# A change to a kernel

A Trainium2 kernel in raw Bass for eight cores. Each change is traced through the code before it is run; then its result is given, and at the end why.

## The inputs

From the reference program:

~~~python
D_MODEL = 1024
BATCH = 1
SEQ = 2048
DEPTH = 1
CHUNK = 64
N_MIXERS = 4
EXPAND = 2
D_INNER = EXPAND * D_MODEL
EPS = 1e-6
CONV_K = 31
FOX_HEAD_DIM = 128
FOX_HEADS = D_INNER // FOX_HEAD_DIM
QUERY_BLOCK = 128
GLA_HEADS = 4
GLA_KEY_DIM = D_INNER // 2
GLA_DK = GLA_KEY_DIM // GLA_HEADS
GLA_DV = D_INNER // GLA_HEADS
GLA_GATE_RANK = 16
GLA_GATE_NORM = 16.0
LRU_CONV_K = 4
LRU_BLOCKS = 16
LRU_BLOCK_W = D_INNER // LRU_BLOCKS
LRU_C = 8.0
kernel_name = "hybrid_interleaved_conv_fox_gla_rglru"
_drawn_inputs = setup_inputs
def setup_inputs(seed: int = 0) -> dict:
    key = jax.random.key(seed)
    ks = iter(jax.random.split(key, 40))
    f32 = jnp.float32
    def nrm(shape, scale):
        return jax.random.normal(next(ks), shape, f32) * scale
    def gain(shape):
        return 1.0 + nrm(shape, 0.01)
    n0, n1, n2, n3 = _count(0), _count(1), _count(2), _count(3)
    E, D = D_INNER, D_MODEL
    a0 = jax.random.uniform(next(ks), (n3, E), f32, 0.9, 0.999)
    s = a0 ** (1.0 / LRU_C)
    lam = jnp.log(s) - jnp.log1p(-s)
    return {
        "x": nrm((BATCH, SEQ, D), 1.0),
        "norm_g": gain((DEPTH, D)),
        "final_g": gain((D,)),
        "conv_w_in": nrm((n0, D, 3 * E), D ** -0.5),
        "conv_w_dw": nrm((n0, CONV_K, E), CONV_K ** -0.5),
        "conv_b_dw": nrm((n0, E), 0.02),
        "conv_ln_g": gain((n0, E)),
        "conv_ln_b": nrm((n0, E), 0.02),
        "conv_w_out": nrm((n0, E, D), E ** -0.5),
        "fox_w_in": nrm((n1, D, 4 * E + FOX_HEADS), D ** -0.5),
        "fox_b_f": 2.0 + nrm((n1, FOX_HEADS), 0.5),
        "fox_w_out": nrm((n1, E, D), E ** -0.5),
        "gla_w_in": nrm((n2, D, 2 * GLA_KEY_DIM + 2 * E), D ** -0.5),
        "gla_w_g1": nrm((n2, D, GLA_GATE_RANK), D ** -0.5),
        "gla_w_g2": nrm((n2, GLA_GATE_RANK, GLA_KEY_DIM), GLA_GATE_RANK ** -0.5),
        "gla_b_g": nrm((n2, GLA_KEY_DIM), 0.02),
        "gla_gn_g": gain((n2, GLA_DV)),
        "gla_w_out": nrm((n2, E, D), E ** -0.5),
        "lru_w_in": nrm((n3, D, 2 * E), D ** -0.5),
        "lru_w_conv": nrm((n3, LRU_CONV_K, E), LRU_CONV_K ** -0.5),
        "lru_b_conv": nrm((n3, E), 0.02),
        "lru_w_a": nrm((n3, LRU_BLOCKS, LRU_BLOCK_W, LRU_BLOCK_W), LRU_BLOCK_W ** -0.5),
        "lru_b_a": nrm((n3, E), 0.02),
        "lru_w_x": nrm((n3, LRU_BLOCKS, LRU_BLOCK_W, LRU_BLOCK_W), LRU_BLOCK_W ** -0.5),
        "lru_b_x": nrm((n3, E), 0.02),
        "lru_lam": lam,
        "lru_w_out": nrm((n3, E, D), E ** -0.5),
    }
def setup_inputs(seed=0):
    import zlib
    import numpy as np
    out = dict(_drawn_inputs(seed))
    spreads = {}
    factors = {'norm_g': 24.663,
     'final_g': 200.0,
     'conv_b_dw': 46.43,
     'conv_ln_g': 200.0,
     'conv_ln_b': 129.333}
    for name, (base, spread) in spreads.items():
        noise = np.random.default_rng([zlib.crc32(name.encode()), seed]).standard_normal(out[name].shape)
        drawn = base * np.exp(spread * noise) if base else spread * noise
        out[name] = __import__('jax').numpy.asarray(drawn.astype(out[name].dtype))
    for name, factor in factors.items():
        out[name] = (out[name] * factor).astype(out[name].dtype)
    return out
~~~

## The kernel

This version passes the check below. Parts that the changes do not touch are left out, as marked.

~~~python
from contextlib import ExitStack
import concourse.bass as bass
from concourse import mybir
CORES = 8
P = 128
SEQ = 2048
D = 1024
E = 2048
TAPS = 31
EPS = 1e-6
BLOCKS = E // P
PAIRS = BLOCKS // 2
KD = D // P
TOK = SEQ // CORES
TILES = TOK // P
PAD = 32
T = PAD + TOK
FIRST = PAD - (TAPS - 1)
X_PIECES = 4
KX = KD // X_PIECES
XC = 96
X_COLS = T // XC
BANK = 512
PART_A, PART_B, PART_G = 0, 1, 2
GATES_AFTER_PAIR = (0, 1, 1, 1, 1, 1, 1, 1)
ACT_TAPS = (14,) * 8
DVE_TAPS = tuple(TAPS - taps for taps in ACT_TAPS)
ADDS = tuple(taps // 2 for taps in ACT_TAPS)
ACT_STEP, DVE_STEP = 3.7, 3.7
LOOK = 6
HEAD_SPLITS = 3
RAW, SPLIT, PROD, PACC, SQ, UBANKS = 10, 5, 3, 6, 3, 4
BY_BLOCK = (0,)
LO_BY_DMA_FROM = 2
SPLIT_B = (3, 5, 7, 9, 11, 13, 15)
LATE = 3
RSTD_AT = 1, 1
OUT_FIRST = 3
SHIFT_PAIRS = 1
CENTER_PAIRS = 2
MERGE_AT = 8
TOTAL_PAIRS = 7
TOTALS_AT = (12, 16, 20)
SQUARES_AT = (1, 3, 5)
Y_GROUPS = [(0, 1), (1, 2)] + [(c, c + 2) for c in range(2, BLOCKS, 2)]
LAST_K = 4
Y_LO_1 = 10
WARM = 9, 5, 5, 4, 1
X_BC_K = 4
def chunk_order():
    order, gates = [(PART_G, 0)], iter(range(1, BLOCKS))
    for p in range(PAIRS):
        for blk in (2 * p, 2 * p + 1):
            order += [(PART_B, blk), (PART_A, blk)]
        order += [(PART_G, next(gates)) for _ in range(GATES_AFTER_PAIR[p])]
    return order + [(PART_G, blk) for blk in gates]
ORDER = chunk_order()
N_IN = len(ORDER)
N_ALL = N_IN + BLOCKS
AT = {chunk: i for i, chunk in enumerate(ORDER)}
def is_full(i):
    if i >= N_IN:
        return False
    kind, blk = ORDER[i]
    return kind == PART_G or kind == PART_B and blk not in SPLIT_B
FULL = [is_full(i) for i in range(N_ALL)]
RAW_GATES = 1 + sum(GATES_AFTER_PAIR[:PAIRS - 1])
def nth_split(i):
    return i - sum(FULL[:i])
SPLIT_CHUNKS = [i for i in range(N_ALL) if not FULL[i]]
def lo_on_dve(i):
    return i >= N_IN or ORDER[i][0] == PART_B or ORDER[i][1] < LO_BY_DMA_FROM
def nth_lo(i):
    return sum(lo_on_dve(j) == lo_on_dve(i) for j in SPLIT_CHUNKS if j < i)
def lo_slot_use(i):
    n = nth_split(i)
    return sum(not lo_on_dve(j) and (nth_split(j) - n) % SPLIT == 0 for j in SPLIT_CHUNKS if j < i) + 1
LAST_SPLIT_IN = max(i for i in SPLIT_CHUNKS if i < N_IN)
def out_after_y(g):
    return [k for k in (2 * g, 2 * g + 1) if OUT_FIRST <= k < BLOCKS]
TAP, MERGE, CENTER, TOTAL_C, TOTAL_S = "tap", "merge", "center", "total_c", "total_s"
def totals_at(p, n):
    steps = []
    if p == CENTER_PAIRS + 1 and n in TOTALS_AT:
        steps.append((TOTAL_C, TOTALS_AT.index(n)))
    if p > CENTER_PAIRS + 1 and p - 1 < TOTAL_PAIRS and n == TOTALS_AT[0]:
        steps.append((TOTAL_C, p - 1))
    if p == CENTER_PAIRS + 2 and n in SQUARES_AT:
        steps.append((TOTAL_S, SQUARES_AT.index(n)))
    if p > CENTER_PAIRS + 2 and p - 2 < TOTAL_PAIRS and n == SQUARES_AT[0]:
        steps.append((TOTAL_S, p - 2))
    return [(what, q, 0, side) for what, q in steps for side in range(2)]
def couples_of(p):
    if p in BY_BLOCK:
        return [(j, s) for s in range(2) for j in range(ADDS[p])]
    return [(j, s) for j in range(ADDS[p]) for s in range(2)]
def adds_of(p):
    if p in BY_BLOCK:
        return [(j, s) for s in range(2) for j in range(1, ADDS[p] + 1)]
    return [(j, 1) for j in range(1, ADDS[p] + 1)]
def add_side(p, s):
    return s if p in BY_BLOCK else 1
COUPLES = [(p, j, s) for p in range(PAIRS) for j, s in couples_of(p)]
COUPLE_AT = {couple: n for n, couple in enumerate(COUPLES)}
ADD_ORDER = [(p, j, s) for p in range(PAIRS) for j, s in adds_of(p)]
ADD_AT = {add: n for n, add in enumerate(ADD_ORDER)}
FILLS = [(p, j, s) for p, j, s in ADD_ORDER if j < ADDS[p]]
FILL_AT = {fill: n for n, fill in enumerate(FILLS)}
def conv_order():
    order = []
    for p in range(PAIRS):
        for n in range(2 * DVE_TAPS[p]):
            order.append((TAP, p, n // 2, n % 2))
            order += totals_at(p, n)
            if p and n == MERGE_AT:
                order += [(MERGE, p - 1, 0, side) for side in range(2)]
            if p == CENTER_PAIRS and n > MERGE_AT and (n - MERGE_AT) % 3 == 0 and (n - MERGE_AT) // 3 <= CENTER_PAIRS:
                order.append((CENTER, (n - MERGE_AT) // 3 - 1, 0, 0))
    return order + [(TOTAL_S, q, 0, side) for q in range(PAIRS - 2, TOTAL_PAIRS) for side in range(2)]
CONV = conv_order()
LAST_MERGES = [(MERGE, PAIRS - 1, 0, side) for side in range(2)]
TAPS_AND_MERGES = len(CONV)
CONV += LAST_MERGES
CONV_AT = {step: n for n, step in enumerate(CONV)}
def paced(count, budget, ready, fixed, cost):
    done, until, left = 0, [], 0.0
    for step in range(N_IN):
        left = min(left, 0.0) + budget - fixed(step)
        while done < count and left > 0 and ready(done) <= step:
            done, left = done + 1, left - cost
        until.append(done)
    return until
def split_next(step):
    return not FULL[step + LOOK] and lo_on_dve(step + LOOK)
def act_ready(n):
    p, _, s = COUPLES[n // 2]
    return AT[PART_A, 2 * p + add_side(p, s)] + (1 if p in (0, PAIRS - 1) else 2)
ACT_UNTIL = paced(2 * len(COUPLES), ACT_STEP, act_ready,
                  lambda i: 0.95 * (not FULL[i + LOOK]) * (1 if lo_on_dve(i + LOOK) else 2) + 0.28 * (ORDER[i][0] != PART_A), 0.41)
def adds_ready(products):
    done = 0
    while done < len(ADD_ORDER):
        p, j, side = ADD_ORDER[done]
        if 2 * COUPLE_AT[p, min(j, ADDS[p] - 1), side] + 2 > products:
            break
        done += 1
    return done
def dve_ready(n):
    what, p, _, _ = CONV[n]
    if what == MERGE:
        return next((i + 2 for i in range(N_IN) if ACT_UNTIL[i] >= 2 * COUPLE_AT[p, ADDS[p] - 1, 1] + 2), N_IN)
    return AT[PART_A, 2 * p + 1] + 1
DVE_UNTIL = paced(TAPS_AND_MERGES, DVE_STEP, dve_ready,
                  lambda i: 1.14 * split_next(i) + 0.37 * (ORDER[i][0] == PART_A), 0.40)
def step_of(n):
    return next((i for i in range(N_IN) if DVE_UNTIL[i] > n), N_IN)
def centered_at(p):
    return CONV_AT[(CENTER, p, 0, 0) if p < CENTER_PAIRS else (MERGE, p, 0, 1)]
SHIFT_STEP = step_of(CONV_AT[MERGE, SHIFT_PAIRS - 1, 0, 1]) + 1
SQUARE_STEP = [max(step_of(centered_at(p)) + 1, step_of(centered_at(0)) + 1 + p) for p in range(PAIRS)]
assert all(FULL[N_IN - LATE:N_IN]) and all(N_IN + k in SPLIT_CHUNKS for k in range(BLOCKS))
assert SHIFT_STEP + 2 <= step_of(CONV_AT[TAP, CENTER_PAIRS, 0, 0]) < N_IN
def conv_block_kernel(nc, xT, x_rows, ident_in, vec_in, w_dw, final_g, w_in, w_out, out):
    f32, f32r = mybir.dt.float32, mybir.dt.float32r
    ALU, ACT = mybir.AluOpType, mybir.ActivationFunctionType
    ctx = ExitStack()
    with ctx:
        base = 16512
        used = [base]
        def place(name, cols, dtype, at=None):
            if at is None:
                at = used[0]
                used[0] = at + 4 * cols
            return nc.alloc_sbuf_tensor_at(name, [P, cols], dtype, offset=at)
# ... lines 175 to 179 left out
        w_raw = place("w_raw", RAW * D, f32)
        w_hi = place("w_hi", SPLIT * D, f32r)
        w_lo = place("w_lo", SPLIT * D, f32r)
# ... lines 183 to 209 left out
        y_lo_2 = place("y_lo_2", (BLOCKS - Y_LO_1) * TOK, f32r, act_at)
        assert BLOCKS + Y_LO_1 <= 3 * KD * T // TOK and (BLOCKS - Y_LO_1) * TOK <= KD * T
        rows = place("rows", TILES * D, f32, v_at)
        fin_g = place("fin_g", D, f32, v_at + 4 * TILES * D)
        sq = place("sq", SQ * 2 * TOK, f32)
        var_bc = place("var_bc", TOK, f32)
        assert used[0] <= 229344, used[0]
# ... lines 217 to 220 left out
        u = [ctx.enter_context(nc.psum_tensor(f"u{n}", [P, BANK], f32)) for n in range(UBANKS)]
        acc = [ctx.enter_context(nc.psum_tensor(f"acc{n}", [P, BANK], f32)) for n in range(2)]
        bc_ps = ctx.enter_context(nc.psum_tensor("bc_ps", [P, BANK], f32))
        col_ps = ctx.enter_context(nc.psum_tensor("col_ps", [P, BANK], f32))
        shift, mean_bc, sq_bc = col_ps[:, 0:TOK], bc_ps[:, 0:TOK], bc_ps[:, TOK:2 * TOK]
        def part(t, n, size):
            return t[:, n * size:(n + 1) * size]
        def hk(t, k, lo=FIRST):
            return t[:, k * T + lo:(k + 1) * T]
        def stationary(t, i, k):
            at = (nth_split(i) % SPLIT) * D + k * P
            return t[:, at:at + P]
        def tap(c, k):
            return v[:, c * T + FIRST + k:c * T + FIRST + k + TOK]
        def weight(c, k):
            return wdw[:, c * TAPS + k:c * TAPS + k + 1]
        def blocks_in(t, g):
            lo, hi = Y_GROUPS[g]
            return t[:, lo * TOK:hi * TOK]
        def y_lo(lo, hi):
            if hi <= Y_LO_1:
                return y_lo_1[:, lo * TOK:hi * TOK]
            return y_lo_2[:, (lo - Y_LO_1) * TOK:(hi - Y_LO_1) * TOK]
        def blocks_of(t):
            return t.rearrange("p (c t) -> p c t", t=TOK)
        def over(ps, n):
            return ps.unsqueeze(1).broadcast_to([P, n, TOK])
        def sem(name):
            return ctx.enter_context(nc.semaphore(name))
        vec_in_sem, ident_loaded, wdw_in, fin_in = sem("vec_in"), sem("ident_in"), sem("wdw_in"), sem("fin_in")
        x_in = [sem(f"x_in{n}") for n in range(X_PIECES)]
        w_in_sem = [sem(f"w_in{n}") for n in range(RAW)]
        rows_in, rows_out = [sem(f"rows_in{n}") for n in range(TILES)], sem("rows_out")
        const_set, x_squared, x_added, x_folded = sem("const_set"), sem("x_squared"), sem("x_added"), sem("x_folded")
        x_col = sem("x_col")
        x_eps_set, x_rstd, x_diag, x_bc = sem("x_eps_set"), sem("x_rstd"), sem("x_diag"), sem("x_bc")
        x_gained, h_set, h_hi_set, h_lo_set = sem("x_gained"), sem("h_set"), sem("h_hi_set"), sem("h_lo_set")
        hi_set, neg_set, lo_set, mm_done = sem("hi_set"), sem("neg_set"), sem("lo_set"), sem("mm_done")
        lo_added = [sem(f"lo_added{n}") for n in range(SPLIT)]
        sig_ready, v_ready, gate_ready, raw_silu = sem("sig_ready"), sem("v_ready"), sem("gate_ready"), sem("raw_silu")
        first_gate = sem("first_gate")
        prod_ready, pool_added, tap_done = sem("prod_ready"), sem("pool_added"), sem("tap_done")
        conv_done, shift_bc, shift_set, centered = sem("conv_done"), sem("shift_bc"), sem("shift_set"), sem("centered")
        squared, sums_done, mean_sq = sem("squared"), sem("sums_done"), sem("mean_sq")
        total_c_set, total_s_set = sem("total_c_set"), sem("total_s_set")
        var_set, var_col = sem("var_set"), sem("var_col")
        v_eps_set, v_rstd, v_diag, v_bc = sem("v_eps_set"), sem("v_rstd"), sem("v_diag"), sem("v_bc")
        mean_off, scaled, swished, gated = sem("mean_off"), sem("scaled"), sem("swished"), sem("gated")
        y_hi_set, y_lo_set, out_done = sem("y_hi_set"), sem("y_lo_set"), sem("out_done")
        fin_scaled, summed, row_sq = sem("fin_scaled"), sem("summed"), sem("row_sq")
        row_eps_set, row_rstd, row_done = sem("row_eps_set"), sem("row_rstd"), sem("row_done")
        def wait_loaded(eng, i):
            eng.wait_ge(w_in_sem[i % RAW], 16 * (i // RAW + 1))
        def wait_lo(eng, i):
            if lo_on_dve(i):
                eng.wait_ge(lo_set, nth_lo(i) + 1)
            else:
                eng.wait_ge(lo_added[nth_split(i) % SPLIT], 16 * lo_slot_use(i))
        def wait_used(eng, i):
            eng.wait_ge(mm_done, i + 1)
        def wait_drained(eng, i):
            kind, blk = ORDER[i]
            eng.wait_ge({PART_A: v_ready, PART_B: sig_ready, PART_G: gate_ready}[kind], blk + 1)
        def free_split_slot(eng, i):
            n = nth_split(i)
            if n >= SPLIT:
                wait_used(eng, SPLIT_CHUNKS[n - SPLIT])
        def adds_through(p, j, side):
            return ADD_AT[p, j, side] + 1
        def taps_through(p, j, side):
            return 2 * sum(DVE_TAPS[:p]) + 2 * j + side + 1
        def wait_centered(eng, p):
            if p < CENTER_PAIRS:
                eng.wait_ge(centered, p + 1)
            else:
                eng.wait_ge(conv_done, 2 * p + 2)
        def source(i):
            if i < N_IN:
                kind, blk = ORDER[i]
                return w_in[kind * BLOCKS + blk]
            return w_out[i - N_IN]
        def wait_raw_free(eng, i):
            if FULL[i]:
                wait_used(eng, i)
            elif lo_on_dve(i):
                eng.wait_ge(lo_set, nth_lo(i) + 1)
            else:
                eng.wait_ge(neg_set, nth_lo(i) + 1)
        block = ctx.enter_context(nc.Block())
        @block.sync
        def _(sp):
            def load_w(i):
                if i >= RAW:
                    wait_raw_free(sp, i - RAW)
                sp.dma_start(part(w_raw, i % RAW, D), source(i)).then_inc(w_in_sem[i % RAW], 16)
            sp.dma_start(vec[:, :], vec_in).then_inc(vec_in_sem, 16)
            for n in range(X_PIECES):
                sp.dma_start(part(x_sb, n, KX * T), xT[n]).then_inc(x_in[n], 16)
            load_w(0)
            sp.dma_start(ident[:, :], ident_in).then_inc(ident_loaded, 16)
            load_w(1)
            sp.dma_start(wdw[:, :], w_dw).then_inc(wdw_in, 16)
            for i in range(2, N_ALL - LAST_K):
                load_w(i)
            sp.wait_ge(conv_done, BLOCKS)
            sp.dma_start(fin_g[:, :], final_g.partition_broadcast(P)).then_inc(fin_in, 16)
            for t in range(TILES):
                sp.dma_start(part(rows, t, D), x_rows[t * P:(t + 1) * P, :]).then_inc(rows_in[t], 16)
            for i in range(N_ALL - LAST_K, N_ALL):
                load_w(i)
            for t in range(TILES):
                for b in range(2):
                    sp.wait_ge(row_done, 2 * t + b + 1)
                    sp.dma_start(out[t * P:(t + 1) * P, b * BANK:(b + 1) * BANK],
                                 part(rows, 2 * t + b, BANK)).then_inc(rows_out, 16)
            sp.wait_ge(rows_out, 2 * TILES * 16)
        @block.scalar
        def _(act):
            def make_hi(i):
                if FULL[i]:
                    return
                wait_loaded(act, i)
                free_split_slot(act, i)
                nc.scalar.activation(part(w_hi, nth_split(i) % SPLIT, D), part(w_raw, i % RAW, D), ACT.Copy)\
                  .then_inc(hi_set, 1)
                if not lo_on_dve(i):
                    nc.scalar.activation(part(w_lo, nth_split(i) % SPLIT, D), part(w_raw, i % RAW, D), ACT.Copy,
                                         scale=-1.0).then_inc(neg_set, 1)
            def drain(i):
                kind, blk = ORDER[i]
                if kind == PART_A:
                    return
                act.wait_ge(mm_done, i + 1)
                if kind == PART_B:
                    if blk >= 2:
                        act.wait_ge(v_ready, blk - 1)
                    nc.scalar.activation(part(sig, blk % 2, T)[:, FIRST:T], u[i % UBANKS][:, FIRST:T], ACT.Sigmoid)\
                      .then_inc(sig_ready, 1)
                else:
                    nc.scalar.activation(part(gate, blk, TOK), u[i % UBANKS][:, 0:TOK],
                                         ACT.Copy if blk < RAW_GATES else ACT.Silu).then_inc(gate_ready, 1)
            def products(lo, hi):
                for r in range(lo, hi):
# ... lines 364 to 366 left out
                    if k == 0:
                        act.wait_ge(v_ready, c + 1)
                        if c >= PACC:
                            act.wait_ge(conv_done, c - PACC + 1)
                    if j == 0:
                        dst = part(pacc, c % PACC, 2 * TOK)
                    else:
                        fill = FILL_AT[p, j, add_side(p, s)]
                        if side == 0 and fill >= PROD and (p in BY_BLOCK or s == 0):
                            act.wait_ge(pool_added, adds_through(*FILLS[fill - PROD]))
                        dst = part(prod, 2 * (fill % PROD) + s, 2 * TOK)
                    dst = dst[:, side * TOK:(side + 1) * TOK]
# ... lines 379 to 381 left out
                    else:
                        nc.scalar.activation(dst, tap(c, k), ACT.Copy, scale=weight(c, k)).then_inc(prod_ready, 1)
            def square(p):
                wait_centered(act, p)
                if p >= SQ:
                    act.wait_ge(total_s_set, 2 * (p - SQ + 1))
                nc.scalar.activation(part(sq, p % SQ, 2 * TOK), part(conv, p, 2 * TOK), ACT.Square).then_inc(squared, 1)
            for n in range(X_PIECES):
                act.wait_ge(x_in[n], 16)
                nc.scalar.activation(part(x_sq, n, KX * T), part(x_sb, n, KX * T), ACT.Square).then_inc(x_squared, 1)
            for i in range(HEAD_SPLITS):
                make_hi(i)
            for n in range(X_PIECES):
                act.wait_ge(h_set, n + 1)
                nc.scalar.activation(part(h_hi, n, KX * T), part(h, n, KX * T), ACT.Copy).then_inc(h_hi_set, 1)
            for i in range(HEAD_SPLITS, LOOK):
                make_hi(i)
            act.wait_ge(wdw_in, 16)
            for i in range(N_IN - LATE):
                if i:
# ... lines 402 to 405 left out
                if i == SHIFT_STEP + 1:
                    act.wait_ge(shift_bc, 1)
                    nc.scalar.activation(shift, bc_ps[:, 0:TOK], ACT.Copy).then_inc(shift_set, 1)
                for p in range(PAIRS):
                    if SQUARE_STEP[p] == i:
# ... lines 411 to 416 left out
            make_hi(N_IN + 1)
            act.wait_ge(sums_done, 1)
            nc.scalar.activation(msq[:, :], bc_ps[:, 0:TOK], ACT.Square).then_inc(mean_sq, 1)
            act.wait_ge(gate_ready, RAW_GATES)
            act.wait_ge(first_gate, 1)
            nc.scalar.activation(gate[:, 0:RAW_GATES * TOK], gate[:, 0:RAW_GATES * TOK], ACT.Silu).then_inc(raw_silu, 1)
            act.wait_ge(var_col, TILES)
            act.wait_ge(v_rstd, 1)
            for t in range(TILES):
                nc.scalar.activation(diag[:, t * P:(t + 1) * P], ident[:, :], ACT.Copy, scale=v_r[:, t:t + 1])\
# ... lines 427 to 429 left out
            def swish(g):
                act.wait_ge(scaled, g + 1)
                for c in range(*Y_GROUPS[g]):
                    nc.scalar.activation(part(conv, c, TOK), part(conv, c, TOK), ACT.Silu,
                                         scale=lng[:, c:c + 1], bias=lnb[:, c:c + 1]).then_inc(swished, 1)
            def split_y(g):
                act.wait_ge(gated, g + 1)
                if g == 0:
                    wait_used(act, LAST_SPLIT_IN)
                nc.scalar.activation(blocks_in(y_hi, g), blocks_in(conv, g), ACT.Copy).then_inc(y_hi_set, 1)
            swish(0)
            for g in range(len(Y_GROUPS)):
# ... lines 442 to 448 left out
            for t in range(TILES):
                for b in range(2):
                    act.wait_ge(summed, 2 * t + b + 1)
                    nc.scalar.activation(u[2 * t + b][:, :], part(rows, 2 * t + b, BANK), ACT.Square,
                                         accum_out=row_ss[:, 2 * t + b:2 * t + b + 1]).then_inc(row_sq, 1)
        @block.vector
        def _(dve):
            def make_lo(i):
                if FULL[i] or not lo_on_dve(i):
                    return
                dve.wait_ge(hi_set, nth_split(i) + 1)
                slot = nth_split(i) % SPLIT
                nc.vector.tensor_tensor(part(w_lo, slot, D), part(w_raw, i % RAW, D),
                                        part(w_hi, slot, D).bitcast(f32), ALU.subtract).then_inc(lo_set, 1)
            def glu(i):
                kind, blk = ORDER[i]
                if kind != PART_A:
                    return
                dve.wait_ge(mm_done, i + 1)
                dve.wait_ge(sig_ready, blk + 1)
                nc.vector.tensor_tensor(part(v, blk, T)[:, FIRST:T], u[i % UBANKS][:, FIRST:T],
                                        part(sig, blk % 2, T)[:, FIRST:T], ALU.mult).then_inc(v_ready, 1)
            def conv_steps(lo, hi):
                for what, p, j, side in CONV[lo:hi]:
                    c = 2 * p + side
                    if what == TAP:
                        conv_tap(p, j, side, c)
                    elif what == MERGE:
                        dve.wait_ge(pool_added, adds_through(p, ADDS[p], add_side(p, side)))
                        dve.wait_ge(tap_done, taps_through(p, DVE_TAPS[p] - 1, side))
                        nc.vector.tensor_tensor(part(conv, c, TOK), dve_sum(p, side),
                                                part(pacc, c % PACC, 2 * TOK)[:, 0:TOK], ALU.add).then_inc(conv_done, 1)
                    elif what == TOTAL_C:
                        wait_centered(dve, p)
                        add_total(mean_bc, all_c, part(conv, c, TOK), c, total_c_set)
                    elif what == TOTAL_S:
                        dve.wait_ge(squared, p + 1)
                        add_total(sq_bc, all_s, part(sq, 2 * (p % SQ) + side, TOK), c, total_s_set)
                    else:
                        dve.wait_ge(shift_set, 1)
                        dve.wait_ge(conv_done, 2 * p + 2)
                        piece = blocks_of(part(conv, p, 2 * TOK))
                        nc.vector.tensor_tensor(piece, piece, over(shift, 2), ALU.subtract).then_inc(centered, 1)
            def add_total(total, all_of, piece, c, done):
                if c == 0:
                    nc.vector.tensor_scalar(total, piece, 1.0, None, op0=ALU.mult).then_inc(done, 1)
                    return
                dve.wait_ge(done, c)
                nc.vector.tensor_tensor(total if c < 2 * TOTAL_PAIRS - 1 else all_of[:, :], total, piece, ALU.add)\
                  .then_inc(done, 1)
            def dve_sum(p, side):
                return part(acc[side], p % 2, TOK)
            def conv_tap(p, j, side, c):
# ... lines 502 to 510 left out
                elif j == 0:
                    dve.wait_ge(shift_set, 1)
                    nc.vector.scalar_tensor_tensor(out=a, in0=tap(c, k), scalar=weight(c, k), in1=shift,
                                                   op0=ALU.mult, op1=ALU.subtract).then_inc(tap_done, 1)
                else:
                    nc.vector.scalar_tensor_tensor(out=a, in0=tap(c, k),
# ... lines 517 to 550 left out
            for n in range(X_PIECES):
                dve.wait_ge(h_hi_set, n + 1)
                nc.vector.tensor_tensor(part(h_lo, n, KX * T), part(h, n, KX * T),
                                        part(h_hi, n, KX * T).bitcast(f32), ALU.subtract).then_inc(h_lo_set, 1)
            for i in range(HEAD_SPLITS, LOOK):
                make_lo(i)
# ... lines 557 to 571 left out
            dve.wait_ge(mean_sq, 1)
            nc.vector.tensor_tensor(var_bc[:, :], sq_bc, msq[:, :], ALU.subtract).then_inc(var_set, 1)
            dve.wait_ge(var_set, 1)
            for t in range(TILES):
# ... lines 576 to 578 left out
            dve.wait_ge(var_col, TILES)
            nc.vector.tensor_scalar(v_eps, v_var, EPS, None, op0=ALU.add).then_inc(v_eps_set, 1)
            def take_mean_off(g):
                piece, n = blocks_of(blocks_in(conv, g)), Y_GROUPS[g][1] - Y_GROUPS[g][0]
                nc.vector.tensor_tensor(piece, piece, over(bc_ps[:, 0:TOK], n), ALU.subtract).then_inc(mean_off, 1)
            def scale(g):
                piece, n = blocks_of(blocks_in(conv, g)), Y_GROUPS[g][1] - Y_GROUPS[g][0]
                dve.wait_ge(mean_off, g + 1)
                nc.vector.tensor_tensor(piece, piece, over(col_ps[:, 0:TOK], n), ALU.mult).then_inc(scaled, 1)
            def apply_gate(g):
                hi = Y_GROUPS[g][1]
                dve.wait_ge(swished, hi)
                dve.wait_ge(raw_silu, 1)
                dve.wait_ge(gate_ready, max(hi, RAW_GATES))
                nc.vector.tensor_tensor(blocks_in(conv, g), blocks_in(conv, g), blocks_in(gate, g), ALU.mult)\
                  .then_inc(gated, 1)
            def split_y(g):
                dve.wait_ge(y_hi_set, g + 1)
                lo, hi = Y_GROUPS[g]
                if lo >= Y_LO_1:
                    wait_used(dve, N_IN - 1)
                nc.vector.tensor_tensor(y_lo(lo, hi), blocks_in(conv, g), blocks_in(y_hi, g).bitcast(f32),
                                        ALU.subtract).then_inc(y_lo_set, 1)
            for g in range(4):
                take_mean_off(g)
# ... lines 604 to 618 left out
            for t in range(TILES):
                dve.wait_ge(rows_in[t], 16)
                for b in range(2):
                    dve.wait_ge(out_done, 2 * t + b + 1)
                    nc.vector.tensor_tensor(part(rows, 2 * t + b, BANK), u[2 * t + b][:, :], part(rows, 2 * t + b, BANK),
                                            ALU.add).then_inc(summed, 1)
                dve.wait_ge(row_sq, 2 * t + 2)
                nc.vector.tensor_scalar(row_eps[:, t:t + 1], row_ss[:, 2 * t:2 * t + 1], row_ss[:, 2 * t + 1:2 * t + 2],
                                        float(D) * EPS, op0=ALU.add, op1=ALU.add).then_inc(row_eps_set, 1)
                dve.wait_ge(row_rstd, t + 1)
                dve.wait_ge(fin_scaled, 1)
# ... lines 630 to 635 left out
        def _(pool):
            pool.wait_ge(vec_in_sem, 16)
            for k in range(KD):
                if k % KX == 0:
                    pool.wait_ge(x_in[k // KX], 16)
                nc.gpsimd.tensor_scalar(part(xg, k, T), part(x_sb, k, T), nrm[:, k:k + 1], 1.0,
                                        op0=ALU.mult, op1=ALU.mult).then_inc(x_gained, 1)
            pool.wait_ge(const_set, 1)
            pool.wait_ge(x_eps_set, 1)
            nc.gpsimd.tensor_tensor(x_r, x_eps, half4[0:XC, 0:X_COLS], ALU.pow).then_inc(x_rstd, 1)
            def add_lo(i):
                if FULL[i] or lo_on_dve(i):
                    return
                pool.wait_ge(neg_set, nth_lo(i) + 1)
                slot = nth_split(i) % SPLIT
                pool.dma_start(part(w_lo, slot, D), source(i), accum_op=ALU.add).then_inc(lo_added[slot], 16)
            def add_products(lo, hi):
                for n in range(lo, hi):
                    p, j, side = ADD_ORDER[n]
                    first = side if p in BY_BLOCK else 0
                    at = ((2 * p + first) % PACC) * 2 * TOK
                    total = pacc[:, at:at + (side - first + 1) * 2 * TOK]
                    if j < ADDS[p]:
                        pool.wait_ge(prod_ready, 2 * COUPLE_AT[p, j, side] + 2)
                        if j > 1:
                            pool.wait_ge(pool_added, adds_through(p, j - 1, side))
                        at = (2 * (FILL_AT[p, j, side] % PROD) + first) * 2 * TOK
                        nc.gpsimd.tensor_tensor(total, total, prod[:, at:at + (side - first + 1) * 2 * TOK], ALU.add)\
                          .then_inc(pool_added, 1)
                    else:
                        pool.wait_ge(pool_added, adds_through(p, ADDS[p] - 1, side))
                        halves = total.rearrange("p (s h t) -> p s h t", h=2, t=TOK)
                        nc.gpsimd.tensor_tensor(halves[:, :, 0, :], halves[:, :, 0, :], halves[:, :, 1, :], ALU.add)\
                          .then_inc(pool_added, 1)
            for i in range(N_IN):
                if i + LOOK < N_IN:
                    add_lo(i + LOOK)
                add_products(adds_ready(ACT_UNTIL[i - 1]) if i else 0, adds_ready(ACT_UNTIL[i]))
            add_products(adds_ready(ACT_UNTIL[N_IN - 1]), len(ADD_ORDER))
            pool.wait_ge(v_eps_set, 1)
            nc.gpsimd.tensor_tensor(v_r, v_eps, half4[:, 0:TILES], ALU.pow).then_inc(v_rstd, 1)
            for t in range(TILES):
                pool.wait_ge(row_eps_set, t + 1)
                nc.gpsimd.tensor_tensor(row_r[:, t:t + 1], row_eps[:, t:t + 1], half4[:, 0:1], ALU.pow).then_inc(row_rstd, 1)
        @block.tensor
        def _(pe):
            pe.wait_ge(const_set, 4)
            def warm_up():
                for n in range(X_PIECES + 1):
                    if n:
                        pe.wait_ge(x_in[n - 1], 16)
                    for _ in range(WARM[n]):
                        nc.tensor.matmul(u[UBANKS - 1][:, 0:P], ones_e[:, :], ones_e[:, :], start=True, stop=True)
            warm_up()
            for half in range(2):
                pe.wait_ge(x_folded, half + 1)
                for n in range(X_COLS):
                    at = half * T + n * XC
                    last = nc.tensor.matmul(col_ps[0:XC, n:n + 1], x_sum[:, at:at + XC], ones[:, 0:1],
                                            start=half == 0 and n == 0, stop=half == 1, skip_group_check=True)
            last.then_inc(x_col, 1)
            def spread_x_rstd():
                pe.wait_ge(x_diag, X_COLS)
                for n in range(X_COLS):
                    last = nc.tensor.matmul(bc_ps[:, n * XC:(n + 1) * XC], ones[0:XC, :], diag[0:XC, n * XC:(n + 1) * XC],
                                            start=True, stop=True)
                last.then_inc(x_bc, 1)
            def spread_rstd():
                pe.wait_ge(v_diag, TILES)
                for t in range(TILES):
                    last = nc.tensor.matmul(col_ps[:, t * P:(t + 1) * P], ones[:, :], diag[:, t * P:(t + 1) * P],
                                            start=True, stop=True)
                last.then_inc(v_bc, 1)
            def project(i):
                lo = PAD if ORDER[i][0] == PART_G else FIRST
                to = u[i % UBANKS][:, 0:TOK] if lo == PAD else u[i % UBANKS][:, FIRST:T]
                if i >= UBANKS:
                    wait_drained(pe, i - UBANKS)
                if FULL[i]:
                    wait_loaded(pe, i)
                    for k in range(KD):
                        if i == 0:
                            if k == X_BC_K:
                                spread_x_rstd()
                            pe.wait_ge(x_gained, k + 1)
                        if i == 1 and k % KX == 0:
                            pe.wait_ge(h_set, k // KX + 1)
                        if (i - (N_IN - LATE), k) == RSTD_AT:
                            spread_rstd()
                        at = (i % RAW) * D + k * P
                        last = nc.tensor.matmul(to, w_raw[:, at:at + P], hk(h if i else xg, k, lo),
                                                start=k == 0, stop=k == KD - 1)
                else:
                    wait_lo(pe, i)
                    for k in range(KD):
                        if i == SPLIT_CHUNKS[0] and k % KX == 0:
                            pe.wait_ge(h_lo_set, k // KX + 1)
                        for n, (w, hp) in enumerate(((w_hi, h_hi), (w_hi, h_lo), (w_lo, h_hi))):
                            last = nc.tensor.matmul(to, stationary(w, i, k), hk(hp, k, lo),
                                                    start=k == 0 and n == 0, stop=k == KD - 1 and n == 2)
                last.then_inc(mm_done, 1)
            def sum_for_shift():
                for c in range(2 * SHIFT_PAIRS):
                    pe.wait_ge(conv_done, c + 1)
                    last = nc.tensor.matmul(bc_ps[:, 0:TOK], ones_s[:, :], part(conv, c, TOK),
                                            start=c == 0, stop=c == 2 * SHIFT_PAIRS - 1)
                last.then_inc(shift_bc, 1)
            def add_totals():
                pe.wait_ge(total_c_set, 2 * TOTAL_PAIRS)
                pe.wait_ge(total_s_set, 2 * TOTAL_PAIRS)
                nc.tensor.matmul(mean_bc, ones_e[:, :], all_c[:, :], start=True, stop=False, skip_group_check=True)
                nc.tensor.matmul(sq_bc, ones_e[:, :], all_s[:, :], start=False, stop=False, skip_group_check=True)
            def add_sums(p):
                wait_centered(pe, p)
                for side in range(2):
                    nc.tensor.matmul(mean_bc, ones_e[:, :], part(conv, 2 * p + side, TOK), start=False,
                                     stop=p == PAIRS - 1 and side == 1, skip_group_check=True)
                pe.wait_ge(squared, p + 1)
                for side in range(2):
                    last = nc.tensor.matmul(sq_bc, ones_e[:, :], part(sq, 2 * (p % SQ) + side, TOK), start=False,
                                            stop=p == PAIRS - 1 and side == 1, skip_group_check=True)
                if p == PAIRS - 1:
                    last.then_inc(sums_done, 1)
# ... lines 759 to 767 left out
            def wait_y(k):
                pe.wait_ge(y_lo_set, next(g for g, (lo, hi) in enumerate(Y_GROUPS) if k < hi) + 1)
            def out_step(k, t, b, last_k):
                i = N_IN + k
                y_parts = part(y_hi, k, TOK), y_lo(k, k + 1)
                for n, (y, w) in enumerate(((0, w_hi), (1, w_hi), (0, w_lo))):
                    at = (nth_split(i) % SPLIT) * D + b * BANK
                    last = nc.tensor.matmul(u[2 * t + b][:, :], y_parts[y][:, t * P:(t + 1) * P],
                                            w[:, at:at + BANK], start=k == 0 and n == 0, stop=last_k and n == 2)
                return last
            for k in range(BLOCKS - LAST_K):
                wait_lo(pe, N_IN + k)
                wait_y(k)
                for t in range(TILES):
                    for b in range(2):
                        if k == 0:
                            wait_drained(pe, N_IN - UBANKS + 2 * t + b)
                        last = out_step(k, t, b, False)
                last.then_inc(mm_done, 1)
# ... lines 787 to 794 left out
def kernel(**inputs):
# ... lines 796 to 799 left out
    def arr(name):
        return np.asarray(inputs[name])
    def by_partition(a):
        return np.ascontiguousarray(a.reshape(-1, P).T)
# ... lines 804 to 827 left out
    args = [nc.dram_tensor(f"{n}_dram", in_maps[0][n].shape, mb.dt.from_np(in_maps[0][n].dtype),
                           kind="ExternalInput").ap() for n in names]
    out = nc.dram_tensor("out_dram", (TOK, D), mb.dt.float32, kind="ExternalOutput").ap()
# ... lines 831 to 834 left out
~~~

## The check

Each version is built for the chip and then run in the instruction-level simulator with its race detector on. The run must end, and the outputs must be finite and agree with the reference within bounds. A version can fail by a data race, a semaphore race, a deadlock, NaN or inf, wrong values, a read of memory that it has not written, or a refusal by the build. The simulator fills memory that was never written with NaN and refuses most reads of bytes that still belong to an earlier tile.

## Change 1, to the kernel above

~~~diff
--- before.py
+++ after.py
@@ -29,10 +29,11 @@
 ACT_STEP, DVE_STEP = 3.7, 3.7
 LOOK = 6
 HEAD_SPLITS = 3
-RAW, SPLIT, PROD, PACC, SQ, UBANKS = 10, 5, 3, 6, 3, 4
+RAW, SPLIT, PROD, PACC, SQ, UBANKS = 6, 7, 3, 6, 3, 4
 BY_BLOCK = (0,)
-LO_BY_DMA_FROM = 2
-SPLIT_B = (3, 5, 7, 9, 11, 13, 15)
+FULL_W, LO_BY_DVE, LO_BY_NEG, HI_BY_CAST = "full", "lo_by_dve", "lo_by_neg", "hi_by_cast"
+LOOK_CAST = 8
+DMA_SEMS = 8
 LATE = 3
 RSTD_AT = 1, 1
 OUT_FIRST = 3
@@ -58,23 +59,38 @@
 N_IN = len(ORDER)
 N_ALL = N_IN + BLOCKS
 AT = {chunk: i for i, chunk in enumerate(ORDER)}
-def is_full(i):
+def way_of(i):
     if i >= N_IN:
-        return False
+        return LO_BY_DVE
     kind, blk = ORDER[i]
-    return kind == PART_G or kind == PART_B and blk not in SPLIT_B
-FULL = [is_full(i) for i in range(N_ALL)]
+    if kind == PART_G:
+        return FULL_W
+    if kind == PART_A:
+        return LO_BY_DVE if blk < 2 else HI_BY_CAST
+    if blk < 2:
+        return FULL_W
+    return LO_BY_DVE if blk % 2 else LO_BY_NEG
+WAY = [way_of(i) for i in range(N_ALL)]
+FULL = [way == FULL_W for way in WAY]
 RAW_GATES = 1 + sum(GATES_AFTER_PAIR[:PAIRS - 1])
+def nth(ways, i):
+    return sum(way in ways for way in WAY[:i])
 def nth_split(i):
-    return i - sum(FULL[:i])
+    return nth((LO_BY_DVE, LO_BY_NEG, HI_BY_CAST), i)
+def nth_raw(i):
+    return nth((FULL_W, LO_BY_DVE, LO_BY_NEG), i)
+def nth_hi(i):
+    return nth((LO_BY_DVE, LO_BY_NEG), i)
+def nth_dve_lo(i):
+    return nth((LO_BY_DVE,), i)
+def nth_neg(i):
+    return nth((LO_BY_NEG, HI_BY_CAST), i)
+def nth_cast(i):
+    return nth((HI_BY_CAST,), i)
 SPLIT_CHUNKS = [i for i in range(N_ALL) if not FULL[i]]
+RAW_CHUNKS = [i for i in range(N_ALL) if WAY[i] != HI_BY_CAST]
 def lo_on_dve(i):
-    return i >= N_IN or ORDER[i][0] == PART_B or ORDER[i][1] < LO_BY_DMA_FROM
-def nth_lo(i):
-    return sum(lo_on_dve(j) == lo_on_dve(i) for j in SPLIT_CHUNKS if j < i)
-def lo_slot_use(i):
-    n = nth_split(i)
-    return sum(not lo_on_dve(j) and (nth_split(j) - n) % SPLIT == 0 for j in SPLIT_CHUNKS if j < i) + 1
+    return WAY[i] == LO_BY_DVE
 LAST_SPLIT_IN = max(i for i in SPLIT_CHUNKS if i < N_IN)
 def out_after_y(g):
     return [k for k in (2 * g, 2 * g + 1) if OUT_FIRST <= k < BLOCKS]
@@ -136,7 +152,7 @@
     p, _, s = COUPLES[n // 2]
     return AT[PART_A, 2 * p + add_side(p, s)] + (1 if p in (0, PAIRS - 1) else 2)
 ACT_UNTIL = paced(2 * len(COUPLES), ACT_STEP, act_ready,
-                  lambda i: 0.95 * (not FULL[i + LOOK]) * (1 if lo_on_dve(i + LOOK) else 2) + 0.28 * (ORDER[i][0] != PART_A), 0.41)
+                  lambda i: 0.95 * {FULL_W: 0, LO_BY_NEG: 2}.get(WAY[i + LOOK], 1) + 0.28 * (ORDER[i][0] != PART_A), 0.41)
 def adds_ready(products):
     done = 0
     while done < len(ADD_ORDER):
@@ -230,6 +246,10 @@
         def stationary(t, i, k):
             at = (nth_split(i) % SPLIT) * D + k * P
             return t[:, at:at + P]
+        def split_slot(t, i):
+            return part(t, nth_split(i) % SPLIT, D)
+        def raw_slot(i):
+            return part(w_raw, nth_raw(i) % RAW, D)
         def tap(c, k):
             return v[:, c * T + FIRST + k:c * T + FIRST + k + TOK]
         def weight(c, k):
@@ -256,7 +276,8 @@
         x_eps_set, x_rstd, x_diag, x_bc = sem("x_eps_set"), sem("x_rstd"), sem("x_diag"), sem("x_bc")
         x_gained, h_set, h_hi_set, h_lo_set = sem("x_gained"), sem("h_set"), sem("h_hi_set"), sem("h_lo_set")
         hi_set, neg_set, lo_set, mm_done = sem("hi_set"), sem("neg_set"), sem("lo_set"), sem("mm_done")
-        lo_added = [sem(f"lo_added{n}") for n in range(SPLIT)]
+        lo_added = [sem(f"lo_added{n}") for n in range(DMA_SEMS)]
+        hi_cast = [sem(f"hi_cast{n}") for n in range(DMA_SEMS)]
         sig_ready, v_ready, gate_ready, raw_silu = sem("sig_ready"), sem("v_ready"), sem("gate_ready"), sem("raw_silu")
         first_gate = sem("first_gate")
         prod_ready, pool_added, tap_done = sem("prod_ready"), sem("pool_added"), sem("tap_done")
@@ -270,12 +291,13 @@
         fin_scaled, summed, row_sq = sem("fin_scaled"), sem("summed"), sem("row_sq")
         row_eps_set, row_rstd, row_done = sem("row_eps_set"), sem("row_rstd"), sem("row_done")
         def wait_loaded(eng, i):
-            eng.wait_ge(w_in_sem[i % RAW], 16 * (i // RAW + 1))
+            n = nth_raw(i)
+            eng.wait_ge(w_in_sem[n % RAW], 16 * (n // RAW + 1))
         def wait_lo(eng, i):
             if lo_on_dve(i):
-                eng.wait_ge(lo_set, nth_lo(i) + 1)
+                eng.wait_ge(lo_set, nth_dve_lo(i) + 1)
             else:
-                eng.wait_ge(lo_added[nth_split(i) % SPLIT], 16 * lo_slot_use(i))
+                eng.wait_ge(lo_added[nth_neg(i) % DMA_SEMS], 16 * (nth_neg(i) // DMA_SEMS + 1))
         def wait_used(eng, i):
             eng.wait_ge(mm_done, i + 1)
         def wait_drained(eng, i):
@@ -300,19 +322,22 @@
                 return w_in[kind * BLOCKS + blk]
             return w_out[i - N_IN]
         def wait_raw_free(eng, i):
-            if FULL[i]:
+            if WAY[i] == FULL_W:
                 wait_used(eng, i)
-            elif lo_on_dve(i):
-                eng.wait_ge(lo_set, nth_lo(i) + 1)
+            elif WAY[i] == LO_BY_DVE:
+                eng.wait_ge(lo_set, nth_dve_lo(i) + 1)
             else:
-                eng.wait_ge(neg_set, nth_lo(i) + 1)
+                eng.wait_ge(neg_set, nth_neg(i) + 1)
         block = ctx.enter_context(nc.Block())
         @block.sync
         def _(sp):
             def load_w(i):
-                if i >= RAW:
-                    wait_raw_free(sp, i - RAW)
-                sp.dma_start(part(w_raw, i % RAW, D), source(i)).then_inc(w_in_sem[i % RAW], 16)
+                if WAY[i] == HI_BY_CAST:
+                    return
+                n = nth_raw(i)
+                if n >= RAW:
+                    wait_raw_free(sp, RAW_CHUNKS[n - RAW])
+                sp.dma_start(raw_slot(i), source(i)).then_inc(w_in_sem[n % RAW], 16)
             sp.dma_start(vec[:, :], vec_in).then_inc(vec_in_sem, 16)
             for n in range(X_PIECES):
                 sp.dma_start(part(x_sb, n, KX * T), xT[n]).then_inc(x_in[n], 16)
@@ -339,13 +364,16 @@
             def make_hi(i):
                 if FULL[i]:
                     return
+                if WAY[i] == HI_BY_CAST:
+                    act.wait_ge(hi_cast[nth_cast(i) % DMA_SEMS], 16 * (nth_cast(i) // DMA_SEMS + 1))
+                    nc.scalar.activation(split_slot(w_lo, i), split_slot(w_hi, i).bitcast(f32), ACT.Copy, scale=-1.0)\
+                      .then_inc(neg_set, 1)
+                    return
                 wait_loaded(act, i)
                 free_split_slot(act, i)
-                nc.scalar.activation(part(w_hi, nth_split(i) % SPLIT, D), part(w_raw, i % RAW, D), ACT.Copy)\
-                  .then_inc(hi_set, 1)
-                if not lo_on_dve(i):
-                    nc.scalar.activation(part(w_lo, nth_split(i) % SPLIT, D), part(w_raw, i % RAW, D), ACT.Copy,
-                                         scale=-1.0).then_inc(neg_set, 1)
+                nc.scalar.activation(split_slot(w_hi, i), raw_slot(i), ACT.Copy).then_inc(hi_set, 1)
+                if WAY[i] == LO_BY_NEG:
+                    nc.scalar.activation(split_slot(w_lo, i), raw_slot(i), ACT.Copy, scale=-1.0).then_inc(neg_set, 1)
             def drain(i):
                 kind, blk = ORDER[i]
                 if kind == PART_A:
@@ -456,10 +484,9 @@
             def make_lo(i):
                 if FULL[i] or not lo_on_dve(i):
                     return
-                dve.wait_ge(hi_set, nth_split(i) + 1)
-                slot = nth_split(i) % SPLIT
-                nc.vector.tensor_tensor(part(w_lo, slot, D), part(w_raw, i % RAW, D),
-                                        part(w_hi, slot, D).bitcast(f32), ALU.subtract).then_inc(lo_set, 1)
+                dve.wait_ge(hi_set, nth_hi(i) + 1)
+                nc.vector.tensor_tensor(split_slot(w_lo, i), raw_slot(i), split_slot(w_hi, i).bitcast(f32),
+                                        ALU.subtract).then_inc(lo_set, 1)
             def glu(i):
                 kind, blk = ORDER[i]
                 if kind != PART_A:
@@ -643,12 +670,17 @@
             pool.wait_ge(const_set, 1)
             pool.wait_ge(x_eps_set, 1)
             nc.gpsimd.tensor_tensor(x_r, x_eps, half4[0:XC, 0:X_COLS], ALU.pow).then_inc(x_rstd, 1)
+            def cast_hi(i):
+                if WAY[i] != HI_BY_CAST:
+                    return
+                free_split_slot(pool, i)
+                pool.dma_start(split_slot(w_hi, i), source(i)).then_inc(hi_cast[nth_cast(i) % DMA_SEMS], 16)
             def add_lo(i):
                 if FULL[i] or lo_on_dve(i):
                     return
-                pool.wait_ge(neg_set, nth_lo(i) + 1)
-                slot = nth_split(i) % SPLIT
-                pool.dma_start(part(w_lo, slot, D), source(i), accum_op=ALU.add).then_inc(lo_added[slot], 16)
+                pool.wait_ge(neg_set, nth_neg(i) + 1)
+                pool.dma_start(split_slot(w_lo, i), source(i), accum_op=ALU.add)\
+                    .then_inc(lo_added[nth_neg(i) % DMA_SEMS], 16)
             def add_products(lo, hi):
                 for n in range(lo, hi):
                     p, j, side = ADD_ORDER[n]
@@ -667,7 +699,13 @@
                         halves = total.rearrange("p (s h t) -> p s h t", h=2, t=TOK)
                         nc.gpsimd.tensor_tensor(halves[:, :, 0, :], halves[:, :, 0, :], halves[:, :, 1, :], ALU.add)\
                           .then_inc(pool_added, 1)
+            for i in range(LOOK_CAST):
+                cast_hi(i)
+            for i in range(LOOK):
+                add_lo(i)
             for i in range(N_IN):
+                if i + LOOK_CAST < N_IN:
+                    cast_hi(i + LOOK_CAST)
                 if i + LOOK < N_IN:
                     add_lo(i + LOOK)
                 add_products(adds_ready(ACT_UNTIL[i - 1]) if i else 0, adds_ready(ACT_UNTIL[i]))
@@ -722,7 +760,7 @@
                             pe.wait_ge(h_set, k // KX + 1)
                         if (i - (N_IN - LATE), k) == RSTD_AT:
                             spread_rstd()
-                        at = (i % RAW) * D + k * P
+                        at = (nth_raw(i) % RAW) * D + k * P
                         last = nc.tensor.matmul(to, w_raw[:, at:at + P], hk(h if i else xg, k, lo),
                                                 start=k == 0, stop=k == KD - 1)
                 else:
~~~

### Trace

1. Hunks in order.
   - Constants: `RAW` 10→6, `SPLIT` 5→7, new `LOOK_CAST`, `DMA_SEMS`.
   - `way_of` and counters: each chunk is FULL, LO_BY_DVE, LO_BY_NEG or HI_BY_CAST; new `nth_*` indices.
   - `ACT_UNTIL`: cost per way.
   - `split_slot`, `raw_slot`: slots of w_hi, w_lo, w_raw.
   - Semaphores: `lo_added` 5→8, `hi_cast` 8 new, `w_in_sem` 6.
   - `wait_loaded`, `wait_lo`, `wait_raw_free`, `load_w`: counts by raw or neg index.
   - `make_hi`: cast branch. `make_lo`: `nth_hi`.
   - Pool: `cast_hi`, `add_lo`, two preloops, the call in the main loop.
   - PE: raw index in `project`.

2. Chunk table from `chunk_order`: 0 G0, 1 B0, 2 A0, 3 B1, 4 A1, 5 B2, 6 A2, 7 B3, 8 A3, 9 G1, then periods of five up to 39 G7, and 40..47 G8..G15. `N_IN` is 48, `N_ALL` 64. The ways are 0, 1, 3 FULL; 2, 4 DVE; then per period NEG, CAST, DVE, CAST, FULL. B2, B4 and the other even B blocks from 2 are newly split. Output chunks 48..63 are DVE.

3. Space: 10+5+5 = 20 tiles of D before, 6+7+7 = 20 after, so `used[0]` is unchanged. Semaphores grow by 7, to roughly 90. Lines 183 to 209 are left out, but sizes placed after w_lo start at the same offsets.

4. Is the cast DMA legal? `pool.dma_start(split_slot(w_hi, i), source(i))` goes from float32 DRAM to an f32r tile. The Trainium skill's DMA page says an f32r destination always casts and that a casting DMA must be issued from GpSimd; this one is. Rows are 4 KiB contiguous over 128 partitions, so descriptors are few. ACT reads the result as f32 by `bitcast(f32)` and writes f32r into w_lo, an ordinary activation.

5. Are values kept? The old path wrote w_lo = rounded(-w), which is -hi, then accumulated w. The cast path writes -hi from the cast w_hi and accumulates w. Both give w - hi. For NEG chunks, hi and -w both come from raw, as A chunks did before. Values agree.

6. Counters against increments. `hi_set` is incremented by chunks 2, 4, 5, 7, …; `make_lo(7)` waits `nth_hi(7)+1` = 4, the fourth increment. `neg_set` is incremented by 5, 6, 8, 10, 11, 13 in index order; `nth_neg(6)+1` = 2 matches. `lo_set` has 2, 4, 7, 12; `nth_dve_lo(7)+1` = 3 matches. There are 14 casts and 21 negs in all.

7. Can two DMAs in flight share one semaphore? The DMA page warns of that. Neg n and n+8 are at least ten splits apart (three negs per four splits). Before neg n+8, its slot waits on the chunk seven splits back, which is later than chunk n; PE, in program order, waited on `lo_added` for n before that `mm_done`. For `hi_cast`, n and n+8 are sixteen splits apart and the same chain covers them. For `w_in_sem[n % 6]`, load n waits `wait_raw_free` of raw n-6, whose readers waited for its load. No mixed counts.

8. Is w_hi overwritten too early? `free_split_slot(pool, i)` waits `mm_done` of the chunk seven splits back. That chunk's readers are PE, and ACT's negation or DVE's subtraction; each feeds `lo_added` or `lo_set`, which PE awaited. The w_lo write of a cast chunk has no `free_split_slot` of its own on ACT; it waits `hi_cast`, and that DMA was issued after the Pool wait, so the order carries over. PE reads w_hi after `lo_added`, which follows `neg_set`, which follows `hi_cast`. Closed by `pool.wait_ge(neg_set, nth_neg(i) + 1)`.

9. Does the raw slot come free too soon? For 5, NEG, raw index 5, load 15 (raw 11) waits `neg_set` ≥ 1. Both ACT reads of raw precede that increment, the hi copy first in ACT's strict FIFO queue; the hi copy is also awaited through the neg, add and PE chain. A cast chunk holds no raw slot, and `load_w` skips it. `project` uses `nth_raw(i) % RAW`, the slot `raw_slot` filled: chunk 9 is raw 7, slot 1 in both.

10. Can Pool lock up at the head? Preloop: `cast_hi(6)` has split index 3, no wait. `add_lo(5)` waits `neg_set` ≥ 1 from ACT's `make_hi(5)` in `range(HEAD_SPLITS, LOOK)`; load 5 has raw index 5, no wait. Pool's `x_gained` and `x_r` work comes earlier, so the h chain is not behind it. Step 0: `cast_hi(8)`, split index 5, no wait; `add_lo(6)` awaits `make_hi(6)`, whose cast was already issued. It closes.

11. Middle: seven splits back is nine chunks, or eight for the last A of a pair. So Pool step i waits on chunk i-1 or i; j = 13 at step 5 waits `mm_done` ≥ 6. Chunk 5 needs `add_lo(5)`, already issued, and bank 1 drained of chunk 1. In general chunk i needs `add_lo(i)`, issued at step i-6, and drain i-4, which needs ACT and DVE only near step i-4; their waits on `pool_added` there belong to earlier Pool steps. ACT's `make_hi(i+6)` needs a cast from Pool step i-2, which needs chunks at most i-2. No cycle appears. The position of `make_hi` among lines 402 to 405 is left out.

12. Last trips: raw index of 39 is 25, of 40..47 is 26..33, of 48 is 34. Load 47 waits chunk 41 used, load 48 waits 42, load 49 waits 43, all before the `LATE` chunks 45..47. `make_hi(N_IN + 1)` precedes ACT's `sums_done` wait and needs chunk 43, whose bank was drained of chunk 39. Load 52 waits 46 used, whose `spread_rstd` needs ACT's `diag`, so `make_hi(52)` must come after it; it belongs to the y groups by `out_after_y`, though the calls are left out.

13. SP now waits for `lo_set` of 53 before load 59 and therefore before `fin_g` and `rows` (formerly 49). Would an engine await `fin_in` ahead of `make_lo(53)`? The printed `fin_scaled` and `rows_in` waits stand at DVE's end; the scaling of fin_g is left out. No printed line closes a cycle. Loads 60..63 wait chunks 54..57, which are used in order.

14. Pacing: DVE's set is the same as before (A0, A1, odd B from 3, outputs), and ACT's cost per period stays 5 × 0.95. For pair 0, ACT does 9 products at step 3, 13 by step 4, 19, 26, and 28 at step 7. With the old costs it also ends at step 7, so the merge is ready at 9 and `SHIFT_STEP` keeps its place; its assertion holds. `WAY[i + LOOK]` reaches 53, inside 64.

15. Forecast: no fault is met in the printed lines. The riskiest new access is the cast DMA into a reused w_hi slot, closed by `free_split_slot(pool, i)`; next are the tighter raw ring and its effect on the end loads, part of whose surroundings is left out. A pass is expected.

Verdict before the run: it passes the check (chance of passing: 78 in 100).

### Result

The version passed the check.

## Why change 1 passed

A near version deadlocked:

~~~text
DeadlockException: Deadlock detected!
simulate(): machine quiescent with 46 timeline(s) still parked — deadlock:
  core 0 I-114: parked on SemWait { wait: SyncWait { sync_type: semaphore, id: 133, ant_name: Some("mm_done"), wait_mode: sem_ge_imm, wait_value: Some(10), wait_reg: None }, receive_overhead_ns: 0 }
  core 0 I-1812: parked on SemWait { wait: SyncWait { sync_type: semaphore, id: 133, ant_name: Some("mm_done"), wait_mode: sem_ge_imm, wait_value: Some(6), wait_reg: None }, receive_overhead_ns: 8 }
[cut]
~~~

From that version to this one:

~~~diff
--- before.py
+++ after.py
@@ -702,4 +702,6 @@
             for i in range(LOOK_CAST):
                 cast_hi(i)
+            for i in range(LOOK):
+                add_lo(i)
             for i in range(N_IN):
                 if i + LOOK_CAST < N_IN:
~~~

The change makes B2, chunk 5, `LO_BY_NEG`, so its low half comes from Pool's accumulating DMA. The main loop issues only `add_lo(i + LOOK)`, starting at chunk 6. Chunk 5 is therefore served only by the added `for i in range(LOOK): add_lo(i)`. In the kernel before the change no such loop was needed: with `LO_BY_DMA_FROM = 2` and even B blocks full, the first DMA-added chunk was A2, chunk 6.

Without the loop, nothing increments `lo_added[0]` for neg index 0. PE waits there for 16 before chunk 5, and `mm_done` stays at 5. The rule comes from the code: each wait needs its increment issued, and PE runs the chunks in order.

The message fits. The wait for 6 is chunk 5's completion, likely Pool's `cast_hi(13)` (split index 9, seven back is chunk 5) or ACT's `drain(5)`. The wait for 10 is likely SP's load of chunk 19, raw index 13, whose slot held full chunk 9. The message names neither engine.

On a chip. No chip run of this version is shown, and a pass in the simulator leaves that open.

The trace in hindsight. The forecast was right. Steps 10 and 11 decided it: step 10 follows `add_lo(5)` in the preloop, and step 11 says chunk 5 needs it "already issued" and finds the wait for 6 at `cast_hi(13)`, which the near version's message repeats. Step 15 names the reused w_hi slot and the raw ring as the main risks and does not mention this single line, which the near run shows to be essential. Recounts agree: raw index 25 for chunk 39, 21 negs, 28 products at step 7. Steps 10 to 13 leaned on left-out lines (placement of `make_hi`, the y groups, scaling of `fin_g`); the pass settles those for the simulator only.

To carry over. When a change moves an early chunk to a path served by a loop that starts a fixed look-ahead later, list the chunks below that look-ahead and find the line that issues each one's producer.
